# Transformer block: two gated FFNs around a convolution and differential-attention mixer

A Trainium2 kernel in Tile, and a series of changes to it. Each change is traced through the code, then its result is given.

The kernel multiplies in F32R pieces: each operand is split into `hi` and `lo`, and in `pair_jobs` TensorE accumulates three products per chunk in PSUM banks handed out by `psd()`. In `pair_jobs`, a projection of one pair of column tiles is a list of seven jobs in `ORDER`; `submit` issues a job's `prep` and keeps up to `AHEAD = 4` jobs waiting before it issues their `run`. Follow-up work such as rope, convolution and the steps of `head(0)` is queued as closures in `k.slow`, and `aside` takes closures from it after jobs. SBUF is shared through tags: "Q" has 19 slots, "C" has 10, "A" and "F" have 4 each, and slots of a tag are given in the order of first writes. Inside `manual_schedule` the four compute engines keep the order of the code, and semaphores derived from tile accesses order the engines and DMAs against each other.

## The inputs

The reference program's inputs, by name, type and shape:

~~~text
x: float32 [1, 1024, 1024]
norm_ffn1: float32 [1, 1024]
ffn1_gate: float32 [1, 1024, 2816]
ffn1_up: float32 [1, 1024, 2816]
ffn1_down: float32 [1, 2816, 1024]
norm_mix: float32 [1, 1024]
w_in: float32 [1, 1024, 5120]
b_gate: float32 [1, 2048]
conv_w: float32 [1, 3, 512]
w_conv_out: float32 [1, 512, 1024]
lambda_q1: float32 [1, 64]
lambda_k1: float32 [1, 64]
lambda_q2: float32 [1, 64]
lambda_k2: float32 [1, 64]
subln_g: float32 [1, 128]
w_attn_out: float32 [1, 512, 1024]
w_o: float32 [1, 1024, 1024]
norm_ffn2: float32 [1, 1024]
ffn2_gate: float32 [1, 1024, 2816]
ffn2_up: float32 [1, 1024, 2816]
ffn2_down: float32 [1, 2816, 1024]
norm_final: float32 [1024]
~~~

## The kernel

This version passes the check below. Parts that the changes do not touch are left out, as marked.

~~~python
import math
from collections import deque
from contextlib import ExitStack
import numpy as np
import concourse.bass as bass
import concourse.tile as tile
from concourse import mybir
from concourse._compat import with_exitstack
from concourse.masks import make_identity
F32 = mybir.dt.float32
F32R = mybir.dt.float32r
AF = mybir.ActivationFunctionType
ALU = mybir.AluOpType
AX = mybir.AxisListType
P = 128
SEQ = 1024
TH = 512
D = 1024
DFF = 2816
NFP = DFF // 256
NWP = 20
EPS = 1e-6
HEADS = 4
LAM_INIT = 0.8 - 0.6 * math.exp(-0.3 * 0)
NEG_BIG = -1.5e38
C_G1, C_GM, C_G2, C_GF = 0, 8, 16, 24
C_BG = 32
C_CW = 48
C_SUB = 60
C_N = 61
ORDER = (2, 1, 7, 6, 4, 5, 3)
A_STEPS = {7: (((0, 0), (0, 0), (1, 0), -1),), 6: (((0, 0), (1, 1), (0, 0), -1),), 5: (((1, 0), (1, 0), (1, 1), 1),)}
A_POST = {6: (((0, 1), (0, 1), (0, 0), -1),)}
A_USE = {1: (0, 0), 2: (0, 1), 3: (0, 1), 4: (1, 1), 5: (1, 0), 6: (0, 0), 7: (0, 0)}
B_STEPS = {7: (((0, 1), (1, 1), (0, 1), -1),), 6: (((0, 0), (0, 1), (0, 0), 1),),
           4: (((1, 0), (1, 0), (0, 0), -1),), 5: (((0, 0), (1, 1), (0, 0), -1),)}
B_USE = {1: (0, 0), 2: (1, 0), 3: (1, 1), 4: (1, 0), 5: (0, 0), 6: (0, 0), 7: (0, 1), 9: (0, 1)}
CHAIN = {2: "z", 1: "x", 7: "w", 6: "x", 4: "w", 5: "x", 3: "x"}
HEADS_OF = (2, 1, 7)
TAKES = {2: (0, 0), 1: (0, 0), 7: (1, 1), 6: (1, 0), 4: (1, 0), 5: (1, 1), 3: (0, 1)}
LAST = {(0, 0): 1, (1, 0): 4, (1, 1): 5, (0, 1): 3}
A_FIRST = {2: (0, 1), 1: (0, 0), 7: (1, 0), 6: (1, 1)}
C_FIRST = {2: (0, 0), 7: (1, 1), 6: (1, 0), 3: (0, 1)}
PLAIN = {(0, 0): 1, (1, 0): 2, (0, 1): 9, (1, 1): 3}
class Operands:
    def __init__(self, k):
        self.k = k
        self.made = {}
        self.left = {}
    def plan(self, i):
        if i in self.left or i in self.made:
            return
        self.left[i] = deque()
        def first():
            self.left[i].extend(self.tiles(i))
        self.left[i].append(None)
        def step():
            l = self.left[i]
            if not l:
                return
            if l[0] is None:
                l.popleft()
                first()
            l.popleft()()
        for _ in range(self.pieces(i)):
            self.k.bg.append(step)
    def get(self, i):
        if i not in self.left and i not in self.made:
            self.plan(i)
        l = self.left[i]
        if l and l[0] is None:
            l.popleft()
            l.extend(self.tiles(i))
        while l:
            l.popleft()()
        return self.made[i]
class Blocks(Operands):
    def __init__(self, k, nk):
        super().__init__(k)
        self.nk = nk
        self.q = [[None, None], [None, None]]
    def pieces(self, i):
        return self.nk
    def tiles(self, i):
        k = self.k
        hi, lo = self.made[i] = (k.t("Q", [P, self.nk, TH], F32R), k.t("Q", [P, self.nk, TH], F32R))
        def one(c):
            for dst, a, b, sign in B_STEPS.get(i, ()):
                d, a, b = (self.q[x][t][:, c, :] for x, t in (dst, a, b))
                k.tt(d, a, b, ALU.add if sign > 0 else ALU.subtract)
            x, t = B_USE[i]
            k.split(self.q[x][t][:, c, :], hi[:, c], lo[:, c], key="b")
        return [lambda c=c: one(c) for c in range(self.nk)]
class Stream(Operands):
    def __init__(self, k, src, chunks):
        super().__init__(k)
        self.src, self.chunks = src, chunks
        self.raw = {}
    def load(self, x):
        i, c = x
        j0, j1 = self.chunks[c]
        r = self.raw[x] = self.k.t("Q", [P, j1 - j0, TH], F32R)
        self.k.nc.sync.dma_start(r.bitcast(F32), self.src[i][:, j0:j1, :])
    def spans(self, x):
        j0, j1 = self.chunks[x[1]]
        return [slice(a, min(a + 2, j1 - j0)) for a in range(0, j1 - j0, 2)]
    def pieces(self, x):
        return len(self.spans(x))
    def tiles(self, x):
        k = self.k
        lo = self.raw.pop(x)
        hi = k.t("Q", list(lo.shape), F32R)
        self.made[x] = hi, lo
        return [lambda s=s: k.split(lo[:, s].bitcast(F32), hi[:, s], lo[:, s], key="b") for s in self.spans(x)]
class K:
    BUFS = {"Q": 19, "A": 4, "F": 4, "C": 10}
    AHEAD = 4
    BG = 4
    HP = 400
    def __init__(self, ctx, tc, io):
        self.tc = tc
        self.nc = tc.nc
        self.io = io
        self.n = 0
        ep = lambda **kw: ctx.enter_context(tc.tile_pool(**kw))
# ... lines 126 to 130 left out
        self.bg = deque()
        self.slow = deque()
        self.rot = self.na = 0
        self.halves = deque()
        self.fixed = False
    def t(self, tag, shape, dtype=F32, bufs=None):
        self.n += 1
        return self.sb.tile(shape, dtype, tag=tag, name=f"{tag}_{self.n}", bufs=bufs or self.BUFS.get(tag, 1))
    def C(self, dtype=F32):
        return self.t("C", [P, TH], dtype)
    PS_BUFS = {"ps": 1, "sc": 2, "ot": 1, "at": 2}
    def ps(self, tag="ps"):
        self.n += 1
        w = SEQ if tag == "sc" else TH
        return self.psum.tile([P, w], F32, tag=tag, name=f"{tag}_{self.n}", bufs=self.PS_BUFS[tag])
    def psd(self):
        kind = ("sc", "at", "sc", "ps", "half", "ot", "half", "at")[self.rot % 8]
        self.rot += 1
        if kind == "half":
            return self.halves.popleft()
        r = self.ps(kind)
        if kind == "sc":
            self.halves.append(r[:, TH:])
            return r[:, :TH]
        return r
    def dt(self, name, shape):
        return self.dram.tile(shape, F32, tag=name, name=name)
    def submit(self, prep, run):
        self.queue.append((run, prep()))
        if len(self.queue) > self.AHEAD:
            self.step()
    def step(self):
        run, a = self.queue.popleft()
        run(a)
    def flush(self):
        while self.queue:
            self.step()
        self.rot, self.halves = 0, deque()
    def aside(self, n=None):
        for _ in range(min(len(self.slow), n or (2 if len(self.slow) > 3 else 1))):
            self.slow.popleft()()
    def background(self, n=None):
        for _ in range(min(len(self.bg), n or self.BG)):
            self.bg.popleft()()
    def share(self, key, frac):
        a = self.acc.get(key, 0.0) + frac
        hit = a >= 1.0 - 1e-9
        self.acc[key] = a - 1.0 if hit else a
        return hit
    def tt(self, out, a, b, op, pool=0.0, key="tt"):
        e = self.nc.gpsimd if self.share(key, pool) else self.nc.vector
        e.tensor_tensor(out, a, b, op)
    def split(self, src, hi, lo, hi_act=1.0, lo_pool=0.0, key="s"):
        if self.share(key + "h", hi_act):
            self.nc.scalar.copy(hi, src)
        else:
            self.nc.vector.tensor_copy(hi, src)
        self.tt(lo, src, hi.bitcast(F32), ALU.subtract, lo_pool, key + "l")
    def a_sums(self, steps, get):
        for dst, a, b, sign in steps:
            self.tt(get(*dst), get(*a), get(*b), ALU.add if sign > 0 else ALU.subtract)
    def make_a(self, i, get, nk):
        self.na += 1
        o = self.t("AF"[self.na % 2], [P, 2, nk, P], F32R)
        self.split(get(*A_USE[i]), o[:, 0], o[:, 1], key="a")
        return o
    def mm3(self, ps, a, b, nk, first=True):
        hi, lo = b
        mm = lambda *x, **kw: self.nc.tensor.matmul(*x, skip_group_check=True, **kw)
        for k in range(nk):
            mm(ps, a[:, 0, k], hi[:, k], start=first and k == 0, stop=False)
            mm(ps, a[:, 0, k], lo[:, k], start=False, stop=False)
            mm(ps, a[:, 1, k], hi[:, k], start=False, stop=k == nk - 1)
    def load_raw(self, src):
        r = self.t("Q", [P, 2, 8, P])
        self.nc.sync.dma_start(r, src)
        return r
    def pair_jobs(self, raw, B, done, single=None):
        nc = self.nc
        C, bank = {}, {}
        def job(n, i):
            def prep():
                get = lambda o, k: raw[:, o, 4 * k : 4 * k + 4, :]
                self.a_sums(A_STEPS.get(i, ()), get)
                a = self.make_a(i, get, 4)
                self.a_sums(A_POST.get(i, ()), get)
                return a
            def run(a):
                b = B.get(i)
                if i in HEADS_OF:
                    bank[CHAIN[i]] = self.psd()
                ps = bank[CHAIN[i]]
                self.mm3(ps, a, b, 4, i in HEADS_OF)
                if n + 1 < len(ORDER):
                    B.plan(ORDER[n + 1])
                self.background()
                o, t = TAKES[i]
                if (o, t) not in C and LAST[o, t] == i and single is not None:
                    single(o, t, ps)
                    return
                if (o, t) not in C:
                    C[o, t] = self.C()
                    nc.scalar.copy(C[o, t], ps)
                else:
                    nc.vector.tensor_tensor(C[o, t], C[o, t], ps, ALU.add)
                if LAST[o, t] == i:
                    done(o, t, C[o, t])
                self.aside()
            return prep, run
        return [job(n, i) for n, i in enumerate(ORDER)]
    def plain_jobs(self, raws, B, dones):
        made, acc = {}, {}
        def job(x, o, t, n, kk):
            def prep():
                if t == 0:
                    self.na += 1
                    a = made[x, o, kk] = self.t("AF"[self.na % 2], [P, 2, 4, P], F32R)
                    self.split(raws[x][:, o, 4 * kk : 4 * kk + 4, :], a[:, 0], a[:, 1], key="pa")
                return made[x, o, kk]
            def run(a):
                hi, lo = B.get(PLAIN[kk, t])
                if n == 0:
                    acc[x, o, t] = self.psd()
                ps = acc[x, o, t]
                mm = self.nc.tensor.matmul
                for q in range(4):
                    mm(ps, a[:, 0, q], hi[:, q], start=n == q == 0, stop=False)
                    mm(ps, a[:, 0, q], lo[:, q], start=False, stop=False)
                    mm(ps, a[:, 1, q], hi[:, q], start=False, stop=n == 1 and q == 3)
                self.background()
                if n == 1:
                    c = self.C()
                    self.nc.scalar.copy(c, ps)
                    dones[x](o, t, c)
            return prep, run
        return [job(x, o, t, n, kk) for t in range(2) for n, kk in enumerate((t, 1 - t)) for x in range(len(raws)) for o in range(2)]
    def two(self, a, b):
        return [x for ab in zip(a, b) for x in ab]
    def res(self, nks, W, B, key, h, scale, done, ahead=None, pre=None):
        nc = self.nc
        bank = {}
        steps = [(i, c) for i in ORDER for c in range(len(nks))]
        end = len(nks) - 1
        def job(m, i, c, j):
            nk = nks[c]
# ... lines 276 to 361 left out
    def ffn_loads(self, wg, wu):
        return [self.load_raw(wg[0]), self.load_raw(wu[0])]
    def ffn_in(self, raws, B, wg, wu, gd, j0=0):
        nc = self.nc
        for j in range(j0, NFP):
            rg, ru = raws
            G = {}
            def gate_done(o, t, c, G=G):
                G[o, t] = c
                nc.scalar.activation(c, c, AF.Silu)
            def gate_single(o, t, ps, G=G):
                G[o, t] = self.C()
                nc.scalar.activation(G[o, t], ps, AF.Silu)
            def up_done(o, t, c, G=G, j=j):
                self.tt(G[o, t], G[o, t], c, ALU.mult)
                self.finished(G, o, t, gd, j)
            def up_single(o, t, ps, G=G, j=j):
                nc.vector.tensor_tensor(G[o, t], G[o, t], ps, ALU.mult)
                self.finished(G, o, t, gd, j)
# ... lines 381 to 401 left out
    CH = ((0, 3), (3, 7), (7, 11))
    def ffn_out(self, hsrc, gd, wd, done, pre=None):
        nc = self.nc
        h = done.h = [[None, None], [None, None]]
        B = Stream(self, gd, self.CH)
        W = {}
# ... lines 408 to 419 left out
    def load_h(self, src):
        h = [[None, None], [None, None]]
        for t in range(2):
            for o in range(2):
                h[o][t] = self.t("Q", [P, 4, TH])
                self.nc.sync.dma_start(h[o][t], src[o][t])
        return h
class Finish:
    def __init__(self, k, gcol, spill):
        self.k, self.gcol, self.spill = k, gcol, spill
        self.h = None
        self.st, self.cnt = {}, {0: 0, 1: 0}
        self.B = Blocks(k, 4)
# ... lines 433 to 451 left out
    def scale(self, t):
        k = self.k
        ps = k.ps() if k.fixed else k.psd()
        with k.tc.high_priority(offset=k.HP):
            k.nc.tensor.matmul(ps, k.ones, self.st[t][0], start=True, stop=True)
            self.r = k.rstd(ps, D, TH)
    def apply(self, t, a, b):
        u = self.B.q[a][t][:, b, :]
        with self.k.tc.high_priority(offset=self.k.HP):
            self.k.tt(u, u, self.r, ALU.mult)
    def after(self, t):
        for i in (1, 2) if t == 0 else (3, 9, 7):
            self.B.plan(i)
class Start:
# ... lines 466 to 489 left out
    WARM = 20
    def gain(self, o, j, neg=False):
        c = C_G1 + 4 * o + j
        return (self.k.ng if neg else self.k.cst)[:, c : c + 1]
    def operand(self, o, t, js):
        nc = self.k.nc
        hi, lo = self.s[o, t]
        for j in js:
            src = self.h[o][t][:, j]
            nc.scalar.activation(hi[:, j], src, AF.Copy, scale=self.gain(o, j))
            nc.vector.scalar_tensor_tensor(lo[:, j], src, self.gain(o, j), hi[:, j].bitcast(F32), ALU.mult, ALU.subtract)
    def squares(self, o, t):
        k, nc = self.k, self.k.nc
        for j in range(4):
            sq = k.C()
            nc.scalar.activation(sq, self.h[o][t][:, j], AF.Square)
            k.add_square(self.st, t, sq)
    def norm(self, t):
        k, nc = self.k, self.k.nc
        ps = self.sc[1][:, :TH] if t == 0 else k.ps("at")
        nc.tensor.matmul(ps, k.ones, self.st[t][0], start=True, stop=True)
        self.r[t] = k.rstd(ps, D, TH)
    def apply(self, t, o):
        for j in range(4):
            u = self.h[o][t][:, j]
            self.k.nc.vector.scalar_tensor_tensor(u, u, self.gain(o, j, True), self.r[t], ALU.mult, ALU.mult)
    def weights(self, x, o, kk):
        k = self.k
        k.na += 1
        a = self.A[x, o, kk] = k.t("AF"[k.na % 2], [P, 2, 4, P], F32R)
        k.split(self.raws[x][:, o, 4 * kk : 4 * kk + 4, :], a[:, 0], a[:, 1], key="pa")
# ... lines 521 to 542 left out
    def run(self, load):
        k = self.k
        XO = [(0, 0), (0, 1), (1, 0), (1, 1)]
        B = self.B.get
# ... lines 547 to 593 left out
        self.B.plan(7)
        return raws
class FinishMix(Finish):
    def __init__(self, k, gcol, spill):
        super().__init__(k, gcol, spill)
        self.ud = {x: k.dt(f"ud{x[0]}{x[1]}", [P, 4, TH]) for x in ((0, 1),)}
    def apply(self, t, a, b):
        super().apply(t, a, b)
        if (a, t) in self.ud:
            self.k.nc.sync.dma_start(self.ud[a, t][:, b, :], self.B.q[a][t][:, b, :])
class FinishOut(Finish):
    def apply(self, t, a, b):
        super().apply(t, a, b)
        self.k.nc.sync.dma_start(self.k.io["out"][a, t, :, b, :], self.B.q[a][t][:, b, :])
    def after(self, t):
        pass
class Mixer:
    def __init__(self, k):
        self.k = k
        d = k.dt
        self.qk = {(w, p): d(f"qk{w}{p}", [4, 64, SEQ]) for w in "qk" for p in range(2)}
        self.vd = [d(f"vd{h}", [P, SEQ]) for h in range(HEADS)]
        self.yd = [[d(f"yd{a}{t}", [P, 2, TH]) for t in range(2)] for a in range(2)]
        self.od = [[d(f"od{a}{t}", [P, 2, TH]) for t in range(2)] for a in range(2)]
        self.gd = [[d(f"gd{w}{j}", [P, 4, TH]) for j in range(4)] for w in range(2)]
        self.bd = [[d(f"bd{a}{t}", [P, 2, TH]) for t in range(2)] for a in range(2)]
    def constants(self):
# ... lines 621 to 630 left out
        lv = k.C()[:, 0:256]
        nc.sync.dma_start(lv, k.io["lambdas"])
        nc.vector.tensor_tensor(lam[:, 0:64], lv[:, 0:64], lv[:, 64:128], ALU.mult)
        nc.vector.tensor_tensor(lam[:, 64:128], lv[:, 128:192], lv[:, 192:256], ALU.mult)
# ... lines 635 to 642 left out
    def rope_done(self, which, p):
        k, nc = self.k, self.k.nc
        X = {}
        def done(o, t, c):
            X[o, t] = c
            if (1 - o, t) not in X:
                return
            x1, x2 = X[0, t], X[1, t]
            cos, sin = self.cs[:, 0, t * TH : (t + 1) * TH], self.cs[:, 1, t * TH : (t + 1) * TH]
            b, d = k.C(), k.C()
            tt = k.tt
            dst = self.qk[which, p]
            def products():
                tt(b, x2, sin, ALU.mult)
                tt(d, x1, sin, ALU.mult)
                tt(x1, x1, cos, ALU.mult)
            def sums():
                tt(x2, x2, cos, ALU.mult)
                tt(x1, x1, b, ALU.subtract)
                tt(x2, x2, d, ALU.add)
                for hh, x in ((0, x1), (1, x2)):
                    for c4 in range(4):
                        nc.sync.dma_start(dst[c4, 32 * hh : 32 * hh + 32, t * TH : (t + 1) * TH], x[32 * c4 : 32 * c4 + 32, :])
            k.slow.extend((products, sums))
        return done
    def v_done(self, p):
        def done(o, t, c):
            self.k.nc.sync.dma_start(self.vd[2 * p + o][:, t * TH : (t + 1) * TH], c)
        return done
    def conv_done(self, j):
        k, nc = self.k, self.k.nc
        X, Z = {}, {}
        def done(o, t, c):
            X[o, t] = c
            if (1 - o, t) not in X:
                return
            z = Z[t] = k.t("C", [P, TH + 2])
            k.tt(z[:, 2:], X[1, t], X[0, t], ALU.mult)
            if len(Z) < 2:
                return
            nc.gpsimd.memset(Z[0][:, 0:2], 0.0)
            nc.vector.tensor_copy(Z[1][:, 0:2], Z[0][:, TH:])
            w = lambda a: k.cst[:, C_CW + 3 * j + a : C_CW + 3 * j + a + 1]
            def half(th):
                zc, z, b = X[0, th], Z[th], k.C()
                nc.sync.dma_start(b, self.bd[j // 2][th][:, j % 2])
                nc.scalar.mul(zc, z[:, 2:], w(2))
                nc.vector.scalar_tensor_tensor(zc, z[:, 1 : TH + 1], w(1), zc, ALU.mult, ALU.add)
                nc.vector.scalar_tensor_tensor(zc, z[:, 0:TH], w(0), zc, ALU.mult, ALU.add)
                def gated():
                    k.tt(zc, zc, b, ALU.mult)
                    nc.sync.dma_start(self.yd[j // 2][th][:, j % 2], zc)
                k.slow.appendleft(gated)
            k.slow.extend((lambda: half(0), lambda: half(1)))
        return done
    def bg_done(self, jp):
        k, nc = self.k, self.k.nc
        def done(o, t, c):
            nc.sync.dma_start(self.bd[jp][t][:, o, :], c)
        return done
    def gate_bias(self, w, j, o):
        c = C_BG + 8 * w + j + 4 * o
        return self.k.cst[:, c : c + 1]
    def gate_done(self, w, j):
        k, nc = self.k, self.k.nc
        def done(o, t, c):
            if w == 0:
                nc.scalar.activation(c, c, AF.Sigmoid, bias=self.gate_bias(w, j, o))
            nc.sync.dma_start(self.gd[w][j][:, 2 * o + t, :], c)
        return done
    PAIRS = ([("g", 0, j) for j in range(4)]
             + [("b", 0), ("k", 0), ("b", 1), ("q", 0), ("c", 0), ("v", 0)]
             + [("c", 1), ("k", 1), ("c", 2), ("q", 1), ("c", 3), ("v", 1)]
             + [("g", 1, j) for j in range(4)])
    def loads(self):
        k = self.k
        return [k.load_raw(k.io["w_in"][0]), k.load_raw(k.io["w_in"][1])]
    def done(self, idx):
        pr = self.PAIRS[idx]
        return {"k": lambda: self.rope_done("k", pr[1]), "q": lambda: self.rope_done("q", pr[1]),
                "v": lambda: self.v_done(pr[1]), "c": lambda: self.conv_done(pr[1]),
                "b": lambda: self.bg_done(pr[1]), "g": lambda: self.gate_done(pr[1], pr[2])}[pr[0]]()
    def head(self, h):
        k, nc = self.k, self.k.nc
        p, c0 = h // 2, 2 * (h % 2)
        kst = k.t("Q", [P, 2, SEQ], F32R)
        v = k.t("Q", [P, 2, 8, P], F32R)
        self.kv[h] = (kst, v)
        for s in range(2):
            kds = []
            for a in range(2):
                kd = k.C()
                for r in range(2):
                    nc.sync.dma_start(kd[64 * r : 64 * r + 64, :], self.qk["k", p][c0 + s][:, a * TH : (a + 1) * TH])
                kds.append(kd)
            yield
            for a, kd in enumerate(kds):
                ks = kst[:, s, a * TH : (a + 1) * TH]
                nc.scalar.copy(ks, kd)
                nc.gpsimd.tensor_tensor(ks[64:128], kd[64:128], ks[64:128].bitcast(F32), ALU.subtract)
                yield
        vraws = []
        for a in range(2):
            vraws.append(k.C())
            nc.sync.dma_start(vraws[a], self.vd[h][:, a * TH : (a + 1) * TH])
        yield
        for a, vraw in enumerate(vraws):
            tp = k.ps("at") if h else k.psd()
            for b in range(4):
                nc.tensor.transpose(tp[:, b * P : (b + 1) * P], vraw[:, b * P : (b + 1) * P], self.ident)
            src = tp.rearrange("p (b n) -> p b n", n=P)
            k.split(src, v[:, 0, 4 * a : 4 * a + 4], v[:, 1, 4 * a : 4 * a + 4], 1.0, 0.0, "v")
            yield
    def load_q(self, h, qp):
        k, nc = self.k, self.k.nc
        p, c0 = h // 2, 2 * (h % 2)
        qraw = k.t("C", [P, 2, 256])
        for r in range(2):
            nc.sync.dma_start(qraw[64 * r : 64 * r + 64], self.qk["q", p][c0 : c0 + 2, :, qp * 256 : (qp + 1) * 256].rearrange("s f n -> f s n"))
        qs = self.qs[h, qp] = k.t("A", [P, 2, 2, 256], F32R)
        yield
        nc.scalar.copy(qs[:, 0], qraw)
        nc.gpsimd.tensor_tensor(qs[:, 1], qraw, qs[:, 0].bitcast(F32), ALU.subtract)
    def score(self, h, qp, qb, s):
        k, nc = self.k, self.k.nc
        qs, kst = self.qs[h, qp], self.kv[h][0]
        n = (2 * qp + qb + 1) * P
        sc = k.ps("sc")
        for a in range(0, n, TH):
            w = min(TH, n - a)
            for hl in range(2):
                nc.tensor.matmul(sc[:, a : a + w], qs[:, hl, s, qb * P : (qb + 1) * P], kst[:, s, a : a + w],
# ... lines 775 to 777 left out
    def peak(self, h, qp, qb, s):
        k, nc = self.k, self.k.nc
        sc = self.sc[h, qp, qb, s]
        if s == 0:
            self.e[h, qp, qb] = k.t("Q", [P, 2, SEQ]), k.t("sm", [P, 8], bufs=4)
        sm = self.e[h, qp, qb][1]
        nc.vector.tensor_reduce(sm[:, s : s + 1], sc, AX.X, ALU.max)
    def expo(self, h, qp, qb, s):
        k, nc = self.k, self.k.nc
        sc = self.sc.pop((h, qp, qb, s))
        e, sm = self.e[h, qp, qb]
        nc.scalar.mul(sm[:, 2 + s : 3 + s], sm[:, s : s + 1], -0.125)
        nc.scalar.activation(e[:, s, : sc.shape[1]], sc, AF.Exp, bias=sm[:, 2 + s : 3 + s], scale=0.125, accum_out=sm[:, 4 + s : 5 + s])
    def scaled(self, h, qp, qb):
        k, nc = self.k, self.k.nc
        e, sm = self.e[h, qp, qb]
        n = (2 * qp + qb + 1) * P
        nc.vector.reciprocal(sm[:, 6:7], sm[:, 4:5])
        nc.gpsimd.tensor_scalar(e[:, 0, :n], e[:, 0, :n], sm[:, 6:7], 1.0, ALU.mult, ALU.mult)
# ... lines 797 to 803 left out
    def turn(self, h, qp, i):
        k, nc = self.k, self.k.nc
        if i > qp:
            return
        tp = k.ps("at").rearrange("p (b q n) -> p b q n", b=2, q=2)
        for b in range(2):
            for qb in range(2):
                if not (i == qp and b == 1 and qb == 0):
                    e = self.e[h, qp, qb][0]
                    nc.tensor.transpose(tp[:, b, qb], e[:, 0, (2 * i + b) * P : (2 * i + b + 1) * P], self.ident)
        self.tp[h, qp, i] = tp
    def turned(self, h, qp, i):
        k = self.k
        if i > qp:
            return
        tp = self.tp.pop((h, qp, i))
        at = self.at[h, qp, i] = k.t("A", [P, 2, 2, 2, P], F32R)
        if i == qp:
            for b in range(2):
                k.split(tp[:, b, b:], at[:, 0, b, b:], at[:, 1, b, b:], 1.0, 0.0, "at")
            for qb in range(2):
                self.e.pop((h, qp, qb))
        else:
            k.split(tp, at[:, 0], at[:, 1], 1.0, 0.0, "at")
    def av(self, h, qp, i):
        k, nc = self.k, self.k.nc
        if i > qp:
            return
        at = self.at.pop((h, qp, i))
        v = self.kv[h][1]
        if i == 0:
            self.ot[h, qp] = k.ps("ot")[:, :256]
        ot = self.ot[h, qp]
        for b in range(2):
            f = 1 if i == qp and b == 1 else 0
            for m, (x, y) in enumerate(((0, 0), (0, 1), (1, 0))):
                nc.tensor.matmul(ot[:, f * P :], v[:, x, 2 * i + b], at[:, y, b, f:].rearrange("p q n -> p (q n)"),
                                 start=i == 0 and b == 0 and m == 0, stop=i == qp and b == 1 and m == 2)
    def result(self, h, qp):
        k, nc = self.k, self.k.nc
        osb = k.C()[:, :256]
        nc.scalar.activation(osb, self.ot.pop((h, qp)), AF.Copy)
        q0 = (qp % 2) * 256
        nc.sync.dma_start(self.od[h // 2][qp // 2][:, h % 2, q0 : q0 + 256], osb)
    def settle(self):
        if self.ready is not None:
            self.ready()
            self.ready = None
    def attend(self, fill, late):
        self.tp, self.at, self.ot = {}, {}, {}
        units = [(h, qp) for h in range(HEADS) for qp in (range(4) if h % 2 == 0 else range(3, -1, -1))]
        for _ in self.first:
            fill()
        empty = iter(())
        nxt = empty
        last = None
        for n in range(len(units) + 2):
            u = units[n] if n < len(units) else None
            p = units[n - 1] if 0 < n <= len(units) else None
            on = lambda f, x, *a: f(*x, *a) if x is not None else None
            ql = self.load_q(*units[n + 1]) if n + 1 < len(units) else empty
            if n % 4 == 1 and n // 4 + 1 < HEADS:
                nxt = self.head(n // 4 + 1)
            next(nxt, None)
            if n >= 13:
                next(late, None)
            next(ql, None)
            on(self.score, u, 0, 0)
            self.settle()
            fill()
            on(self.peak, u, 0, 0)
            on(self.expo, u, 0, 0)
            on(self.score, u, 0, 1)
            self.settle()
            if last is not None:
# ... lines 879 to 885 left out
            fill()
            next(nxt, None)
            if n >= 13:
                next(late, None)
            on(self.score, u, 1, 0)
            self.settle()
# ... lines 892 to 897 left out
            fill()
            next(ql, None)
            on(self.score, u, 1, 1)
            self.settle()
# ... lines 902 to 915 left out
            on(self.combine, u, 1)
            next(nxt, None)
            if n >= 13:
                next(late, None)
            last = p
    def plain(self, idxs, f):
        k, nc = self.k, self.k.nc
        H = {(0, 0): f.B.get(1), (1, 0): f.B.get(2), (1, 1): f.B.get(3)}
# ... lines 924 to 932 left out
        def weights(i, o):
            if i not in raw:
                raw[i] = k.load_raw(k.io["w_in"][i])
            r = []
            for kk in range(2):
                a = k.t("F", [P, 2, 4, P], F32R)
                k.split(raw[i][:, o, 4 * kk : 4 * kk + 4, :], a[:, 0], a[:, 1], 1.0, 0.5, "pw")
                r.append(a)
            return r
        ws = weights(*todo[0])
        yield
        for n, (i, o) in enumerate(todo):
            a = ws
            _, w, j = self.PAIRS[i]
            for t in range(2):
                self.settle()
                ps = k.ps()
                c = 0
                for kk in range(2) if t == 0 else (1, 0):
                    hi, lo = H[kk, t]
                    for q in range(4):
# ... lines 954 to 957 left out
                            def ready(ps=ps, o=o, t=t, w=w, j=j):
                                g = k.C()
                                nc.scalar.copy(g, ps)
                                nc.sync.dma_start(self.gd[w][j][:, 2 * o + t, :], g)
                            self.ready = ready
                        if q % 2:
                            yield
                if t == 0 and n + 1 < len(todo):
                    ws = weights(*todo[n + 1])
                if t == 1 and o == 0 and i + 1 in idxs:
                    raw[i + 1] = k.load_raw(k.io["w_in"][i + 1])
        self.settle()
    def split_y(self, src):
        k = self.k
        r = k.t("Q", [P, 2, 2, TH], F32R)
        for j in range(2):
            k.split(src[:, j], r[:, 0, j], r[:, 1, j], 0.7, 0.4, "y")
        return r
    def merge(self, w, yq, wsrc, m):
        k, nc = self.k, self.k.nc
        def weights(n, j, o):
            raw = k.t("C", [P, 4, P])
            nc.sync.dma_start(raw, wsrc[j][:, o])
            a = k.t("FA"[n % 2] if w == 1 else "F", [P, 2, 4, P], F32R)
            k.split(raw, a[:, 0], a[:, 1], 1.0, 0.5 if w == 0 else 0.0, "ma")
            return a
        def gates(j, o, t):
            g = k.C()
            nc.sync.dma_start(g, self.gd[w][j][:, 2 * o + t, :])
            if w == 1:
                nc.scalar.activation(g, g, AF.Sigmoid, bias=self.gate_bias(w, j, o))
            return g
        todo = [(j, o) for j in range(4) for o in range(2)]
        if w == 0:
            seq = [(x, t) for n in range(0, 8, 2) for t in range(2) for x in todo[n : n + 2]]
        else:
            seq = [(x, t) for t in (1, 0) for x in todo]
        ws = {x: weights(n, *x) for n, x in enumerate(todo[:2])}
        for n, ((j, o), t) in enumerate(seq):
            g = gates(j, o, t)
            a = ws[j, o]
            self.settle()
            ps = k.psd() if self.dense else k.ps()
            c = 0
            for kk in range(4):
                if c == 6:
                    yield
                b = yq[kk // 2][t]
                for x, y in ((0, 0), (0, 1), (1, 0)):
                    nc.tensor.matmul(ps, a[:, x, kk], b[:, y, kk % 2], start=c == 0, stop=c == 11)
                    c += 1
            if len(ws) < 8 and (w == 1 or n % 4 > 1):
                ws[todo[len(ws)]] = weights(len(ws), *todo[len(ws)])
            ms = m[o][t][:, j]
            if w == 0:
                def ready(ms=ms, ps=ps, g=g):
                    nc.scalar.copy(ms, ps)
                    nc.gpsimd.tensor_tensor(ms, ms, g, ALU.mult)
                self.ready = ready
                if self.dense:
                    self.settle()
            else:
                nc.vector.tensor_tensor(g, ps, g, ALU.mult)
                k.tt(ms, ms, g, ALU.add)
            yield
    NPLAIN = 4
    def run(self, raws, f, load_h, done, pre):
        k, nc, io = self.k, self.k.nc, self.k.io
        B = f.B
        self.kv, self.qs, self.e, self.sc = {}, {}, {}, {}
        self.ready, self.dense = None, False
        raws = list(raws)
        ns = NWP - self.NPLAIN
        def project(jobs):
            for n, (p, r) in enumerate(jobs):
                if n in (2, 4) and len(raws) < ns:
                    raws.append(k.load_raw(io["w_in"][len(raws)]))
                k.submit(p, r)
        project(k.plain_jobs(raws[:2], B, [self.done(0), self.done(1)]))
        doubles = lambda idx: project(k.two(*(k.pair_jobs(raws[i], B, self.done(i)) for i in (idx, idx + 1))))
        doubles(2)
        ET = mybir.EngineType
        with k.tc.manual_schedule(engines={ET.PE, ET.DVE, ET.Activation, ET.Pool}):
            self.first = self.head(0)
            for idx in range(4, ns, 2):
                if idx == 4:
                    self.cs = k.t("Q", [P, 2, SEQ])
                    nc.sync.dma_start(self.cs, io["rope"])
                if idx == ns - 2:
                    k.slow.extend([lambda: next(self.first, None)] * 9)
                doubles(idx)
            m = [[k.t("Q", [P, 4, TH]) for t in range(2)] for a_ in range(2)]
            yq = [[None, None], [None, None]]
            def values():
                for t in range(2):
                    for a in range(2):
                        yq[a][t] = k.t("Q", [P, 2, 2, TH], F32R)
                        y = [k.C(), k.C()]
                        for j in range(2):
                            nc.sync.dma_start(y[j], self.yd[a][t][:, j])
                        yield
                        for j in range(2):
                            k.split(y[j], yq[a][t][:, 0, j], yq[a][t][:, 1, j], 1.0, 1.0, "y")
            oq = [[None, None], [None, None]]
            def normed():
                Y = {}
                for t in (1, 0):
                    Y[t] = k.t("Q", [P, 4, TH])
                    for a in range(2):
                        nc.sync.dma_start(Y[t][:, 2 * a : 2 * a + 2], self.od[a][t])
                for t in (1, 0):
                    pss = []
                    for a in range(2):
                        oq[a][t] = k.t("Q", [P, 2, 2, TH], F32R)
                    for i in range(4):
                        sq = k.C()
                        nc.scalar.activation(sq, Y[t][:, i], AF.Square)
                        pss.append(k.psd())
                        nc.tensor.matmul(pss[i], k.ones, sq, start=True, stop=True)
                        yield
                    for i in range(4):
                        y = Y[t][:, i]
                        r = k.rstd_light(pss[i], P)
                        nc.vector.scalar_tensor_tensor(y, y, self.gsub, r, ALU.mult, ALU.mult)
                        k.split(y, oq[i // 2][t][:, 0, i % 2], oq[i // 2][t][:, 1, i % 2], 1.0, 0.0, "oq")
                        yield
            def filling():
                yield from self.plain(range(ns, NWP), f)
                for _ in late:
                    pass
                yield from self.merge(0, yq, io["w_conv_out"], m)
            late = values()
            fill = filling()
            queries = self.load_q(0, 0)
            next(queries)
            next(fill)
            k.step()
            for _ in queries:
                pass
            k.flush()
            while k.slow:
                k.aside()
            self.attend(lambda: next(fill, None), late)
            self.settle()
        self.dense = True
        k.rot, k.halves = 0, deque()
        for _ in normed():
            next(fill, None)
            next(fill, None)
        for _ in fill:
            pass
        for _ in self.merge(1, oq, io["w_attn_out"], m):
            pass
        W = {}
        for o, kk in A_FIRST.values():
            W[o, kk] = k.t("Q", [P, 4, TH])
            nc.sync.dma_start(W[o, kk], io["w_o"][kk, o])
        done.h = load_h()
        Bm = Blocks(k, 4)
        Bm.q = m
        k.res([4], lambda o, kk, c: W[o, kk], Bm, lambda i, c: i, done.h, 1.0, done, None, pre)
@with_exitstack
def block_kernel(ctx, tc, io):
    k = K(ctx, tc, io)
    quads = lambda name: [[k.dt(f"{name}{o}{t}", [P, 4, TH]) for t in range(2)] for o in range(2)]
    gquads = lambda name: {i: k.dt(f"{name}{i}", [P, NFP, TH]) for i in ORDER}
    h1d, h2d = quads("h1d"), quads("h2d")
    g1d, g2d = gquads("g1d"), gquads("g2d")
    xq = [[io["x"][o, t] for t in range(2)] for o in range(2)]
    raws = {}
    k.setup()
    ET = mybir.EngineType
    with tc.manual_schedule(engines={ET.PE, ET.DVE, ET.Activation, ET.Pool}):
        f = Start(k, xq, io["ffn1_gate"][0], io["ffn1_up"][0], g1d)
        r = f.run(lambda: [k.load_raw(io[n][1]) for n in ("ffn1_gate", "ffn1_up")])
    k.ffn_in(r, f.B, io["ffn1_gate"], io["ffn1_up"], g1d, 1)
    f = FinishMix(k, C_GM, h1d)
    mix = Mixer(k)
    mix.constants()
    k.ffn_out(xq, g1d, io["ffn1_down"], f, lambda: raws.update(m=mix.loads()))
    f2 = Finish(k, C_G2, h2d)
    mix.run(raws["m"], f, lambda: k.load_h(h1d), f2,
            lambda: raws.update(f2=k.ffn_loads(io["ffn2_gate"], io["ffn2_up"])))
    k.ffn_in(raws["f2"], f2.B, io["ffn2_gate"], io["ffn2_up"], g2d)
    f = FinishOut(k, C_GF, None)
    k.ffn_out(h2d, g2d, io["ffn2_down"], f)
    k.flush()
    k.background(100)
def _pairs(w, cols):
    kt = w.shape[0] // P
    a = w.reshape(kt, P, -1, P)[:, :, cols]
    a = a.reshape(kt, P, len(cols) // 2, 2, P)
    return np.ascontiguousarray(a.transpose(2, 1, 3, 0, 4))
def _quads(w):
    kt = w.shape[0] // P
    a = w.reshape(2, kt // 2, P, 2, TH)
    return np.ascontiguousarray(a.transpose(0, 3, 2, 1, 4))
def _cols(v):
    return v.reshape(-1, P).T
def _rope():
    p = (10000.0 ** (np.arange(0, 64, 2) / 64.0)).astype(np.float32)
    inv = np.float32(1.0) / p
    ang = (np.arange(SEQ, dtype=np.float32)[:, None] * inv[None, :]).astype(np.float64)
    cos, sin = np.cos(ang).astype(np.float32), np.sin(ang).astype(np.float32)
    return np.stack([np.tile(cos.T, (4, 1)), np.tile(sin.T, (4, 1))], axis=1)
def _w_in(w):
    c = {"xc": 0, "bg": 512, "cg": 1024, "q": 1536, "k": 2048, "v": 2560, "gc": 3072, "ga": 4096}
    tiles = []
    for kind, *r in Mixer.PAIRS:
        if kind in "kq":
            for half in range(2):
                tiles.append(np.concatenate([c[kind] + (4 * r[0] + i) * 64 + 32 * half + np.arange(32) for i in range(4)]))
        elif kind == "v":
            tiles += [c["v"] + (2 * r[0] + o) * P + np.arange(P) for o in range(2)]
# ... lines 1172 to 1178 left out
def kernel(**inputs):
# ... lines 1180 to 1184 left out
    def down(w):
        return _quads(w.reshape(NFP, 2, P, D).transpose(1, 0, 2, 3).reshape(DFF, D))
# ... lines 1187 to 1194 left out
    arrays = {
        "x": xT.reshape(2, 4, P, 2, TH).transpose(0, 3, 2, 1, 4),
        "consts": consts,
        "lambdas": np.broadcast_to(lam, (P, 256)),
        "rope": _rope(),
        "ffn1_gate": _pairs(i["ffn1_gate"][0], seq), "ffn1_up": _pairs(i["ffn1_up"][0], seq),
        "ffn1_down": down(i["ffn1_down"][0]),
        "ffn2_gate": _pairs(i["ffn2_gate"][0], seq), "ffn2_up": _pairs(i["ffn2_up"][0], seq),
        "ffn2_down": down(i["ffn2_down"][0]),
        "w_in": _w_in(i["w_in"][0]),
        "w_conv_out": _pairs(i["w_conv_out"][0], far), "w_attn_out": _pairs(i["w_attn_out"][0], far),
        "w_o": _quads(i["w_o"][0]),
# ... lines 1207 to 1209 left out
    io = {n: nc.dram_tensor(f"in_{n}", a.shape, F32, kind="ExternalInput").ap() for n, a in arrays.items()}
    io["out"] = nc.dram_tensor("out_0", (2, 2, P, 4, TH), F32, kind="ExternalOutput").ap()
# ... lines 1212 to 1218 left out
~~~

## The check

Each version is built for the chip and then run in the instruction-level simulator with its race detector on. The run must end, and the outputs must be finite and agree with the reference within bounds. A version can fail by a data race (a PSUM bank conflict among them), a semaphore race, a deadlock, NaN or inf, wrong values, a read of memory that it has not written, or a refusal by the build. The simulator fills memory that was never written with NaN and refuses most reads of bytes that still belong to an earlier tile. Tile gives a tile its slot at its first write; tiles of one tag take their slots in the order in which the code first writes them, while other ready work may be reordered; a deadlock over slots is found when the kernel is built.

## Change 1, to the kernel above

~~~diff
--- before.py
+++ after.py
@@ -166,8 +166,8 @@
         while self.queue:
             self.step()
         self.rot, self.halves = 0, deque()
-    def aside(self, n=None):
-        for _ in range(min(len(self.slow), n or (2 if len(self.slow) > 3 else 1))):
+    def aside(self, n=1):
+        for _ in range(min(len(self.slow), n)):
             self.slow.popleft()()
     def background(self, n=None):
         for _ in range(min(len(self.bg), n or self.BG)):
@@ -692,7 +692,7 @@
                 def gated():
                     k.tt(zc, zc, b, ALU.mult)
                     nc.sync.dma_start(self.yd[j // 2][th][:, j % 2], zc)
-                k.slow.appendleft(gated)
+                k.slow.append(gated)
             k.slow.extend((lambda: half(0), lambda: half(1)))
         return done
     def bg_done(self, jp):
@@ -711,8 +711,8 @@
             nc.sync.dma_start(self.gd[w][j][:, 2 * o + t, :], c)
         return done
     PAIRS = ([("g", 0, j) for j in range(4)]
-             + [("b", 0), ("k", 0), ("b", 1), ("q", 0), ("c", 0), ("v", 0)]
-             + [("c", 1), ("k", 1), ("c", 2), ("q", 1), ("c", 3), ("v", 1)]
+             + [("b", 0), ("k", 0), ("v", 0), ("q", 0), ("b", 1), ("k", 1), ("v", 1), ("q", 1)]
+             + [("c", j) for j in range(4)]
              + [("g", 1, j) for j in range(4)])
     def loads(self):
         k = self.k
@@ -854,6 +854,8 @@
         units = [(h, qp) for h in range(HEADS) for qp in (range(4) if h % 2 == 0 else range(3, -1, -1))]
         for _ in self.first:
             fill()
+        for _ in self.load_q(*units[0]):
+            pass
         empty = iter(())
         nxt = empty
         last = None
@@ -1034,18 +1036,18 @@
                     raws.append(k.load_raw(io["w_in"][len(raws)]))
                 k.submit(p, r)
         project(k.plain_jobs(raws[:2], B, [self.done(0), self.done(1)]))
-        doubles = lambda idx: project(k.two(*(k.pair_jobs(raws[i], B, self.done(i)) for i in (idx, idx + 1))))
-        doubles(2)
         ET = mybir.EngineType
         with k.tc.manual_schedule(engines={ET.PE, ET.DVE, ET.Activation, ET.Pool}):
             self.first = self.head(0)
-            for idx in range(4, ns, 2):
+            for idx in range(2, ns, 2):
                 if idx == 4:
                     self.cs = k.t("Q", [P, 2, SEQ])
                     nc.sync.dma_start(self.cs, io["rope"])
-                if idx == ns - 2:
-                    k.slow.extend([lambda: next(self.first, None)] * 9)
-                doubles(idx)
+                if idx == ns - 4:
+                    k.slow.extend([lambda: next(self.first, None)] * 7)
+                project(k.two(*(k.pair_jobs(raws[i], B, self.done(i)) for i in (idx, idx + 1))))
+            k.flush()
+            k.aside(100)
             m = [[k.t("Q", [P, 4, TH]) for t in range(2)] for a_ in range(2)]
             yq = [[None, None], [None, None]]
             def values():
@@ -1088,15 +1090,7 @@
                 yield from self.merge(0, yq, io["w_conv_out"], m)
             late = values()
             fill = filling()
-            queries = self.load_q(0, 0)
-            next(queries)
             next(fill)
-            k.step()
-            for _ in queries:
-                pass
-            k.flush()
-            while k.slow:
-                k.aside()
             self.attend(lambda: next(fill, None), late)
             self.settle()
         self.dense = True
~~~

The change reorders PAIRS so that c pairs run together, runs one slow closure per aside call, appends gated, moves pairs 2 and 3 into the manual schedule, advances head(0), and drains once with aside(100). Two things are to be checked: whether every gated closure stores its part of yd before values() reads it, and whether the "C" slots suffice while two conv_done closures hold tiles.

`aside` evaluates `range(min(len(self.slow), n))` once. After `k.flush()` the queue holds pair 14's first `gated`, pair 15's two `half` closures and pair 14's second `gated`. `k.aside(100)` runs these four and leaves the two `gated` closures of pair 15 queued. That fault concerns values; slots are settled earlier, at the build.

Tag "C" has 10 slots. The seventh `next(self.first, None)` loads two `vraws`, whose transposes wait for `attend`. Then pairs 12 and 13, `("c", 0)` and `("c", 1)`, finish. One `half` of pair 12 has run, so it holds `X[0, 0]`, `X[0, 1]`, `Z[1]` and `b`. Pair 13 holds `X[0, 0]`, `X[1, 1]`, `X[0, 1]` and `Z[0]`. The sum is 10.

Pair 13's `k.tt(z[:, 2:], X[1, t], X[0, t], ALU.mult)` needs an eleventh slot on VectorE. Pair 13's tiles wait for this product and its own closures, pair 12's for its second `half` and its `gated` closures, `vraws` for transposes behind the matmuls of pairs 14 and 15. All stand behind the product in manual order, so no slot is ever freed.

Verdict: it deadlocks.

Result: the version deadlocked.

~~~text
DeadlockException: Deadlock detected!
Tile C_819_6917 (needed by I-6918, InstTensorTensor from kernel.py::182) is waiting for a slot of tag 'C' of pool 'sb' (bufs=10); all of that tag's slots are held by C_786_6648, C_791_6673, C_796_6717, C_797_6719, C_802_6757, C_810_6840, C_814_6889, C_815_6891, C_816_6895, C_818_6915.
If the tiles on a line above must be live at the same time, raise bufs= for their tag or give some of them another tag.
  line 1206, in kernel: with tile.TileContext(nc, schedule_with_timeline_sim=True) as tc:
~~~

## Change 2, to the kernel above

~~~diff
--- before.py
+++ after.py
@@ -854,6 +854,8 @@
         units = [(h, qp) for h in range(HEADS) for qp in (range(4) if h % 2 == 0 else range(3, -1, -1))]
         for _ in self.first:
             fill()
+        for _ in self.load_q(*units[0]):
+            pass
         empty = iter(())
         nxt = empty
         last = None
@@ -1046,6 +1048,9 @@
                 if idx == ns - 2:
                     k.slow.extend([lambda: next(self.first, None)] * 9)
                 doubles(idx)
+            k.flush()
+            while k.slow:
+                k.aside()
             m = [[k.t("Q", [P, 4, TH]) for t in range(2)] for a_ in range(2)]
             yq = [[None, None], [None, None]]
             def values():
@@ -1088,15 +1093,7 @@
                 yield from self.merge(0, yq, io["w_conv_out"], m)
             late = values()
             fill = filling()
-            queries = self.load_q(0, 0)
-            next(queries)
             next(fill)
-            k.step()
-            for _ in queries:
-                pass
-            k.flush()
-            while k.slow:
-                k.aside()
             self.attend(lambda: next(fill, None), late)
             self.settle()
         self.dense = True
~~~

The change flushes the queued projection jobs and empties k.slow before m and the fill generators are set up, and moves load_q for the first unit into attend. Two things are to be checked: whether qs[0, 0] is written from a completed qk["q", 0] before the first score reads it, and whether the "A", "F" and "C" slots can be freed in the new order of first writes.

`self.qk["q", 0]` is stored by the `sums` closures of pair 7, eight DMAs for each `t`. `k.flush()` runs every queued job, and `while k.slow:` tests the queue again after each `aside`, so closures pushed meanwhile run too. Both come before `self.attend(`, where `load_q(*units[0])` loads unit (0, 0). The Trainium skill, page "DMA: Bandwidth & Descriptors", says that a shared queue does not order a read after a write; here the tracked DRAM tile makes the load wait for completion. The `for` exhausts the generator, so the copy and the subtraction that fill `qs` precede `on(self.score, u, 0, 0)`, which reads it.

After the flush, every matmul that reads a job's "A" or "F" tile is already issued. After the drain, so is every reader of the closures' "C" tiles; nine steps of `head(0)` include both transposes of `vraws`. The two "F" tiles of `weights(*todo[0])`, the one "C" tile `qraw` and the one "A" tile `qs` therefore wait only for earlier instructions. No circle can form.

Verdict: it passes the check.

Result: the version passed the check.

## Change 3, on top of change 2

~~~diff
--- before.py
+++ after.py
@@ -692,7 +692,7 @@
                 def gated():
                     k.tt(zc, zc, b, ALU.mult)
                     nc.sync.dma_start(self.yd[j // 2][th][:, j % 2], zc)
-                k.slow.appendleft(gated)
+                k.slow.append(gated)
             k.slow.extend((lambda: half(0), lambda: half(1)))
         return done
     def bg_done(self, jp):
@@ -710,13 +710,16 @@
                 nc.scalar.activation(c, c, AF.Sigmoid, bias=self.gate_bias(w, j, o))
             nc.sync.dma_start(self.gd[w][j][:, 2 * o + t, :], c)
         return done
-    PAIRS = ([("g", 0, j) for j in range(4)]
-             + [("b", 0), ("k", 0), ("b", 1), ("q", 0), ("c", 0), ("v", 0)]
-             + [("c", 1), ("k", 1), ("c", 2), ("q", 1), ("c", 3), ("v", 1)]
+    PAIRS = ([("g", 0, 0), ("g", 0, 1), ("g", 0, 2), ("k", 0), ("g", 0, 3), ("q", 0)]
+             + [("b", 0), ("k", 1), ("b", 1), ("q", 1), ("v", 0), ("c", 0)]
+             + [("v", 1), ("c", 1), ("c", 2), ("c", 3)]
              + [("g", 1, j) for j in range(4)])
     def loads(self):
         k = self.k
-        return [k.load_raw(k.io["w_in"][0]), k.load_raw(k.io["w_in"][1])]
+        r = [k.load_raw(k.io["w_in"][0]), k.load_raw(k.io["w_in"][1])]
+        self.cs = k.t("Q", [P, 2, SEQ])
+        k.nc.sync.dma_start(self.cs, k.io["rope"])
+        return r
     def done(self, idx):
         pr = self.PAIRS[idx]
         return {"k": lambda: self.rope_done("k", pr[1]), "q": lambda: self.rope_done("q", pr[1]),
@@ -747,7 +750,7 @@
             nc.sync.dma_start(vraws[a], self.vd[h][:, a * TH : (a + 1) * TH])
         yield
         for a, vraw in enumerate(vraws):
-            tp = k.ps("at") if h else k.psd()
+            tp = k.ps("at")
             for b in range(4):
                 nc.tensor.transpose(tp[:, b * P : (b + 1) * P], vraw[:, b * P : (b + 1) * P], self.ident)
             src = tp.rearrange("p (b n) -> p b n", n=P)
@@ -1036,21 +1039,15 @@
                     raws.append(k.load_raw(io["w_in"][len(raws)]))
                 k.submit(p, r)
         project(k.plain_jobs(raws[:2], B, [self.done(0), self.done(1)]))
-        doubles = lambda idx: project(k.two(*(k.pair_jobs(raws[i], B, self.done(i)) for i in (idx, idx + 1))))
-        doubles(2)
         ET = mybir.EngineType
         with k.tc.manual_schedule(engines={ET.PE, ET.DVE, ET.Activation, ET.Pool}):
             self.first = self.head(0)
-            for idx in range(4, ns, 2):
-                if idx == 4:
-                    self.cs = k.t("Q", [P, 2, SEQ])
-                    nc.sync.dma_start(self.cs, io["rope"])
-                if idx == ns - 2:
-                    k.slow.extend([lambda: next(self.first, None)] * 9)
-                doubles(idx)
+            for idx in range(2, ns, 2):
+                if idx == ns - 4:
+                    k.slow.extend([lambda: next(self.first, None)] * 7)
+                project(k.two(*(k.pair_jobs(raws[i], B, self.done(i)) for i in (idx, idx + 1))))
             k.flush()
-            while k.slow:
-                k.aside()
+            k.aside(100)
             m = [[k.t("Q", [P, 4, TH]) for t in range(2)] for a_ in range(2)]
             yq = [[None, None], [None, None]]
             def values():
~~~

The change reorders PAIRS, loads cs in loads(), appends gated, puts pairs 2 and 3 in the manual schedule, advances seven steps of head(0), uses "at" for its transposes, and drains with aside(100). Two things are to be checked: whether the "Q" slots suffice with cs held from loads() onward, and whether every gated closure stores its part of yd before values() reads it.

`cs` is written in `loads()` and read by `rope_done` up to pair 9, so it keeps a "Q" slot through pairs 2 and 3, which now stand inside `manual_schedule`. The first `run` with `i` 6 is the seventh of 14 jobs; it plans product 4, and `self.background()` makes it. Eleven preps are issued by then and `raws[4]`, `raws[5]` are loaded.

"Q" then holds ten tiles of products 1, 2, 3, 7 and 6, the `hi` of product 4, `cs`, `raws[2]` to `raws[5]`, and the `[P, 4, TH]` quarters `q[0][0]`, `q[1][0]` and `q[1][1]`: 19 of 19. The `lo` of product 4 is the twentieth, written on VectorE. `raws[2]` and `raws[3]` await three more preps on VectorE behind it; `q[1][0]` awaits this split, the other quarters product 5, the rest later jobs. The circle closes.

At the second place, `aside` counts once: `k.aside(100)` runs pair 15's two `half` closures and leaves the `gated` closures they append. That concerns values; the slot circle is met first, at the build.

Verdict: it deadlocks.

Result: the version deadlocked.

~~~text
DeadlockException: Deadlock detected!
Tile Q_634_5332 (needed by I-5335, InstTensorTensor from kernel.py::182) is waiting for a slot of tag 'Q' of pool 'sb' (bufs=19); all of that tag's slots are held by Q_516_4334, Q_518_4339, Q_535_4472, Q_536_4473, Q_538_4494, Q_539_4495, Q_543_4508, Q_555_4611, Q_577_4830, Q_582_4873, Q_592_4943, Q_593_4944, Q_597_4990, Q_598_4991, Q_610_5147, Q_615_5187, Q_627_5282, Q_628_5283, Q_633_5331.
If the tiles on a line above must be live at the same time, raise bufs= for their tag or give some of them another tag.
  line 1206, in kernel: with tile.TileContext(nc, schedule_with_timeline_sim=True) as tc:
~~~

## Change 4, on top of change 2

~~~diff
--- before.py
+++ after.py
@@ -166,8 +166,8 @@
         while self.queue:
             self.step()
         self.rot, self.halves = 0, deque()
-    def aside(self, n=None):
-        for _ in range(min(len(self.slow), n or (2 if len(self.slow) > 3 else 1))):
+    def aside(self, n=1):
+        for _ in range(min(len(self.slow), n)):
             self.slow.popleft()()
     def background(self, n=None):
         for _ in range(min(len(self.bg), n or self.BG)):
@@ -692,7 +692,7 @@
                 def gated():
                     k.tt(zc, zc, b, ALU.mult)
                     nc.sync.dma_start(self.yd[j // 2][th][:, j % 2], zc)
-                k.slow.appendleft(gated)
+                k.slow.append(gated)
             k.slow.extend((lambda: half(0), lambda: half(1)))
         return done
     def bg_done(self, jp):
@@ -711,8 +711,8 @@
             nc.sync.dma_start(self.gd[w][j][:, 2 * o + t, :], c)
         return done
     PAIRS = ([("g", 0, j) for j in range(4)]
-             + [("b", 0), ("k", 0), ("b", 1), ("q", 0), ("c", 0), ("v", 0)]
-             + [("c", 1), ("k", 1), ("c", 2), ("q", 1), ("c", 3), ("v", 1)]
+             + [("b", 0), ("k", 0), ("v", 0), ("q", 0), ("b", 1), ("k", 1), ("v", 1), ("q", 1)]
+             + [("c", j) for j in range(4)]
              + [("g", 1, j) for j in range(4)])
     def loads(self):
         k = self.k
@@ -747,7 +747,7 @@
             nc.sync.dma_start(vraws[a], self.vd[h][:, a * TH : (a + 1) * TH])
         yield
         for a, vraw in enumerate(vraws):
-            tp = k.ps("at") if h else k.psd()
+            tp = k.ps("at")
             for b in range(4):
                 nc.tensor.transpose(tp[:, b * P : (b + 1) * P], vraw[:, b * P : (b + 1) * P], self.ident)
             src = tp.rearrange("p (b n) -> p b n", n=P)
@@ -1041,16 +1041,15 @@
         ET = mybir.EngineType
         with k.tc.manual_schedule(engines={ET.PE, ET.DVE, ET.Activation, ET.Pool}):
             self.first = self.head(0)
-            for idx in range(4, ns, 2):
+            for idx in range(2, ns, 2):
                 if idx == 4:
                     self.cs = k.t("Q", [P, 2, SEQ])
                     nc.sync.dma_start(self.cs, io["rope"])
-                if idx == ns - 2:
-                    k.slow.extend([lambda: next(self.first, None)] * 9)
-                doubles(idx)
+                if idx == ns - 4:
+                    k.slow.extend([lambda: next(self.first, None)] * 7)
+                project(k.two(*(k.pair_jobs(raws[i], B, self.done(i)) for i in (idx, idx + 1))))
             k.flush()
-            while k.slow:
-                k.aside()
+            k.aside(100)
             m = [[k.t("Q", [P, 4, TH]) for t in range(2)] for a_ in range(2)]
             yq = [[None, None], [None, None]]
             def values():
~~~

The change reorders PAIRS, slows aside to one closure, appends gated, uses "at" for the transposes of head(0), starts the manual loop at index 2 after doubles(2), and drains with aside(100). Two things are to be checked: whether every gated closure stores its part of yd before values() reads it, and whether raws[2] and raws[3] hold unmodified weights at each projection that starts from them.

`aside` counts once. After the flush, `k.slow` holds four closures, pair 15's two `half` among them; `k.aside(100)` leaves the two `gated` closures that they append. `a_sums` writes into `raw` in place, so after `doubles(2)` the pass at `idx` 2 starts from changed `raws[2]` and `raws[3]`. Neither place holds, but both faults concern values, and the build meets a slot circle first.

Each `project` call loads two raws until there are 16. The extra pass moves these loads one step forward, so `raws[14]` and `raws[15]` are loaded at `idx` 10. At `idx` 12, "Q" holds 14 tiles of seven products, `cs` and `raws[12]` to `raws[15]`: 19 of 19.

The second step of `head(0)` runs at the third submit of that round. Its `nc.scalar.copy(ks, kd)` first writes `kst`, the twentieth tile. `raws[12]` and `raws[13]` await eleven more preps, whose `hi` copies stand behind this one on ScalarE. `cs` awaits pair 11's last rope closures, which are not queued yet; products and later raws await later jobs. ScalarE keeps the code's order, so no slot is freed.

Verdict: it deadlocks.

Result: the version deadlocked.

~~~text
DeadlockException: Deadlock detected!
Tile Q_801_6843 (needed by I-6869, InstTensorCopy from kernel.py::741) is waiting for a slot of tag 'Q' of pool 'sb' (bufs=19); all of that tag's slots are held by Q_535_4472, Q_536_4473, Q_538_4494, Q_539_4495, Q_591_4941, Q_592_4942, Q_596_4988, Q_597_4989, Q_626_5280, Q_627_5281, Q_632_5329, Q_633_5330, Q_638_5378, Q_639_5379, Q_670_5680, Q_736_6274, Q_743_6316, Q_768_6558, Q_775_6600.
If the tiles on a line above must be live at the same time, raise bufs= for their tag or give some of them another tag.
  line 1208, in kernel: with tile.TileContext(nc, schedule_with_timeline_sim=True) as tc:
~~~

## Change 5, on top of change 2

~~~diff
--- before.py
+++ after.py
@@ -166,8 +166,8 @@
         while self.queue:
             self.step()
         self.rot, self.halves = 0, deque()
-    def aside(self, n=None):
-        for _ in range(min(len(self.slow), n or (2 if len(self.slow) > 3 else 1))):
+    def aside(self, n=1):
+        for _ in range(min(len(self.slow), n)):
             self.slow.popleft()()
     def background(self, n=None):
         for _ in range(min(len(self.bg), n or self.BG)):
@@ -692,7 +692,7 @@
                 def gated():
                     k.tt(zc, zc, b, ALU.mult)
                     nc.sync.dma_start(self.yd[j // 2][th][:, j % 2], zc)
-                k.slow.appendleft(gated)
+                k.slow.append(gated)
             k.slow.extend((lambda: half(0), lambda: half(1)))
         return done
     def bg_done(self, jp):
@@ -747,7 +747,7 @@
             nc.sync.dma_start(vraws[a], self.vd[h][:, a * TH : (a + 1) * TH])
         yield
         for a, vraw in enumerate(vraws):
-            tp = k.ps("at") if h else k.psd()
+            tp = k.ps("at")
             for b in range(4):
                 nc.tensor.transpose(tp[:, b * P : (b + 1) * P], vraw[:, b * P : (b + 1) * P], self.ident)
             src = tp.rearrange("p (b n) -> p b n", n=P)
@@ -1036,21 +1036,18 @@
                     raws.append(k.load_raw(io["w_in"][len(raws)]))
                 k.submit(p, r)
         project(k.plain_jobs(raws[:2], B, [self.done(0), self.done(1)]))
-        doubles = lambda idx: project(k.two(*(k.pair_jobs(raws[i], B, self.done(i)) for i in (idx, idx + 1))))
-        doubles(2)
         ET = mybir.EngineType
         with k.tc.manual_schedule(engines={ET.PE, ET.DVE, ET.Activation, ET.Pool}):
             self.first = self.head(0)
-            for idx in range(4, ns, 2):
+            for idx in range(2, ns, 2):
                 if idx == 4:
                     self.cs = k.t("Q", [P, 2, SEQ])
                     nc.sync.dma_start(self.cs, io["rope"])
-                if idx == ns - 2:
-                    k.slow.extend([lambda: next(self.first, None)] * 9)
-                doubles(idx)
+                if idx == ns - 4:
+                    k.slow.extend([lambda: next(self.first, None)] * 7)
+                project(k.two(*(k.pair_jobs(raws[i], B, self.done(i)) for i in (idx, idx + 1))))
             k.flush()
-            while k.slow:
-                k.aside()
+            k.aside(100)
             m = [[k.t("Q", [P, 4, TH]) for t in range(2)] for a_ in range(2)]
             yq = [[None, None], [None, None]]
             def values():
~~~

The change runs one slow closure per aside call, appends gated, moves pairs 2 and 3 into the manual schedule, advances seven steps of head(0), uses "at" for its transposes, and drains with aside(100). Two things are to be checked: whether the "C" slots held by rope_done, conv_done and head can be freed in order, and whether every gated closure stores to yd before values() reads it.

Tag "C" has 10 slots. At `idx` 12 seven steps of `self.first` enter `k.slow` ahead of the last closures of pairs 10 and 11, `("c", 1)` and `("k", 1)`, and `aside` takes one per job. When the seventh step has loaded `vraws`, pair 10 holds `X[0, 0]`, `X[0, 1]`, `Z[0]` and `Z[1]`, pair 11 holds `X[0, 1]` and `X[1, 1]`, pairs 12 and 13 hold one `C[0, 0]` each, and `vraws` holds two: 10.

The next job, pair 12 with `i` 7, issues `nc.scalar.copy(C[o, t], ps)` for an eleventh tile. Pair 10 waits for `half`, whose `nc.scalar.mul(zc, z[:, 2:], w(2))` stands behind that copy on ScalarE. Pair 11 waits for `products`, queued behind both `half` closures on VectorE. Pairs 12 and 13 wait for closures not yet queued, `vraws` for transposes in `attend`. No slot is freed.

The second place holds: the flush's last two `aside` calls run pair 14's `half` closures, and `k.aside(100)` counts and runs their two `gated` closures. The circle at the build decides.

Verdict: it deadlocks.

Result: the version deadlocked.

~~~text
DeadlockException: Deadlock detected!
Tile Q_785_6619 (needed by I-6620, InstDMACopy from kernel.py::206) is waiting for a slot of tag 'Q' of pool 'sb' (bufs=19); all of that tag's slots are held by Q_535_4472, Q_536_4473, Q_538_4494, Q_539_4495, Q_591_4941, Q_592_4942, Q_596_4988, Q_597_4989, Q_626_5282, Q_627_5283, Q_632_5331, Q_633_5332, Q_638_5380, Q_639_5381, Q_641_5415, Q_739_6280, Q_747_6331, Q_773_6565, Q_777_6573.
Tile C_802_6727 (needed by I-6728, InstTensorCopy from kernel.py::233) is waiting for a slot of tag 'C' of pool 'sb' (bufs=10); all of that tag's slots are held by C_750_6350, C_761_6445, C_767_6499, C_779_6590, C_780_6592, C_782_6613, C_788_6638, C_793_6663, C_798_6707, C_799_6709.
If the tiles on a line above must be live at the same time, raise bufs= for their tag or give some of them another tag.
[cut]
~~~
